# A change to a kernel

A Trainium2 kernel in Tile. Each change is traced through the code before it is run; then its result is given, and at the end why.

## The inputs

From the reference program:

~~~python
D_MODEL = 1024
BATCH = 1
SEQ = 2048
DEPTH = 1
CHUNK = 64
D_MIX = D_MODEL
EPS = 1e-6
NEG = -1e30
ATT_HEAD_DIM = 64
D_ATT = D_MIX // 4
ATT_HEADS = D_ATT // ATT_HEAD_DIM
ATT_LEFT_CHUNKS = 8
ATT_BAND = (ATT_LEFT_CHUNKS + 1) * CHUNK
MAX_REL = 128
N_REL = 2 * MAX_REL + 1
D_ML = D_MIX // 2
ML_HEADS = 4
ML_HEAD_DIM = D_ML // ML_HEADS
ML_CONV = 4
D_CONV = D_MIX - D_ATT - D_ML
CONV_WIDTH = 31
IN_SIZES = (D_ATT, D_ATT, D_ATT, D_ATT,
            D_ML, D_ML, D_ML, D_ML, D_ML,
            ML_HEADS, ML_HEADS,
            D_CONV, D_CONV, D_CONV)
D_IN = 4 * D_ATT + 5 * D_ML + 2 * ML_HEADS + 3 * D_CONV
kernel_name = "hybrid_chunk_attn_mlstm_conformer_conv"
_first_inputs = setup_inputs
_narrow_inputs = setup_inputs
~~~

The reference program's inputs, by name, type and shape:

~~~text
x: float32 [1, 2048, 1024]
norm_g: float32 [1, 1024]
w_in: float32 [1, 1024, 4360]
att_q_g: float32 [1, 64]
att_k_g: float32 [1, 64]
att_rel_bias: float32 [1, 4, 257]
ml_qk_conv_w: float32 [1, 4, 1024]
ml_qk_conv_b: float32 [1, 1024]
ml_b_i: float32 [1, 4]
ml_b_f: float32 [1, 4]
ml_out_g: float32 [1, 512]
cv_dw_w: float32 [1, 31, 256]
cv_dw_b: float32 [1, 256]
cv_ln_g: float32 [1, 256]
cv_ln_b: float32 [1, 256]
w_out: float32 [1, 1024, 1024]
~~~

## The kernel

This version passes the check below. Parts that the changes do not touch are left out, as marked.

~~~python
import collections
from contextlib import ExitStack
import concourse.bass as bass
import concourse.tile as tile
from concourse import mybir
from concourse.masks import make_identity
from concourse._compat import with_exitstack
F32 = mybir.dt.float32
F32R = mybir.dt.float32r
AF = mybir.ActivationFunctionType
ALU = mybir.AluOpType
AX = mybir.AxisListType
P = 128
S = 2048
D = 1024
TQ = 512
NQ = S // TQ
NB = TQ // P
KT = D // P
CS = 0.25 * 128.0 ** -0.5
# ... lines 21 to 31 stand in the diff
PLAN = ([("kv", TM, 8)] + [(f"c{a}{j}", CM, 2) for j in range(2) for a in "ba"]
# ... lines 33 to 42 stand in the diff
for _n, _k, _c in PLAN:
    PIECES[_n] = list(range(_at, _at + _c))
    _at += _c
NPIECE = _at
GATED = set(PIECES["qg"])
def order_of(q):
    return [f"out{i}" for i in range(8)] if q == NQ else (LATER if q else FIRST) + TAIL
LOG = None
@with_exitstack
def kernel_body(ctx: ExitStack, tc: tile.TileContext, x, xT, wp, wq, norm_g, qg, kg, bias, far,
                       mcw, mcb, gb, ml_g, cvw, cvb, ln_g, ln_b, out):
    nc = tc.nc
    PE, V, A, G = nc.tensor, nc.vector, nc.scalar, nc.gpsimd
    free = {"V": 0.0, "A": 0.0, "G": 0.0, "D": 0.0}
    wrote, read, grain = {}, {}, {}
    class Pool:
        def __init__(self, name, bufs, space=None):
            self.bufs, self.rings = bufs, {}
            self.pool = ctx.enter_context(tc.tile_pool(name=name, bufs=bufs, **({"space": space} if space else {})))
        def old(self, tag, bufs=None):
            ring = self.rings.get(tag, [])
            bufs = bufs or self.bufs
            return max([v for k, v in ends[ring[-bufs]].items()] + [0.0]) if len(ring) >= bufs else 0.0
        def tile(self, shape, dt, name, tag, bufs=None, cut=None, **k):
            t = self.pool.tile(shape, dt, name=name, tag=tag, **({"bufs": bufs} if bufs else {}), **k)
            n = t.tensor.name
            ends[n] = {"old": self.old(tag, bufs)}
            wrote[n, -1] = ends[n]["old"]
            if cut:
                grain[n] = cut
            self.rings.setdefault(tag, []).append(n)
            return t
    ends = collections.defaultdict(dict)
    const = Pool("const", 1)
    wpool = Pool("wpool", 2)
    dram = Pool("dram", 1, bass.MemoryType.DRAM)
    xpool = Pool("xpool", 2)
    io = Pool("io", 2)
    sl = Pool("sl", 2)
    sm = Pool("sm", 3)
    ps_mm = Pool("ps_mm", 2, bass.MemoryType.PSUM)
    ps_s = Pool("ps_s", 1, bass.MemoryType.PSUM)
    ps_t = Pool("ps_t", 2, bass.MemoryType.PSUM)
    ps_o = Pool("ps_o", 1, bass.MemoryType.PSUM)
    def ctile(shape, name, dt=F32):
# ... lines 88 to 102 stand in the diff
    mhalf = ctile([P, 16], "mhalf")
    G.memset(mhalf, -0.5)
    gx = ctile([P, KT], "gx")
# ... lines 106 to 120 left out
        dma(out=gqk, in_=qg.partition_broadcast(P))
        dma(out=kg_t, in_=kg.partition_broadcast(P))
        V.scalar_tensor_tensor(out=gqk, in0=gqk, scalar=0.125, in1=kg_t, op0=ALU.mult, op1=ALU.mult)
        dma(out=cvw_t, in_=cvw)
        V.tensor_scalar_mul(cvw_t, cvw_t, 0.5)
        dma(out=cvb_t, in_=cvb)
        dma(out=bias_t, in_=bias.rearrange("h p k -> p h k"))
        dma(out=far_t, in_=far.partition_broadcast(P))
        G.memset(bias_t[0:64, :, 192:256], NEG)
        dma(out=gb_t, in_=gb.partition_broadcast(P))
        dma(out=mcw_t, in_=mcw)
        dma(out=mcb_t, in_=mcb)
        dma(out=mlg, in_=ml_g)
        V.tensor_scalar_mul(mlg, mlg, 0.5)
        dma(out=lng, in_=ln_g)
        dma(out=lnb, in_=ln_b)
# ... lines 137 to 154 left out
    clk = {"t": 0.0, "tap": 0.0}
# ... lines 156 to 163 left out
        at = ap.offset % pitch
# ... lines 165 to 168 left out
    def busy(*aps):
        return max([max(read.get(k, 0.0), wrote.get(k, 0.0)) for ap in aps for k in keys(ap)]
                   + [wrote.get((ap.tensor.name, -1), 0.0) for ap in aps] + [0.0])
# ... lines 172 to 186 left out
    class Engine:
        def __init__(self, eng, key):
            self.eng, self.key = eng, key
        def __getattr__(self, name):
            fn = getattr(self.eng, name)
            def call(*a, **k):
                i = fn(*a, **k)
                aps = [v for v in a if isap(v)]
                out_ = [k["out"]] if "out" in k else aps[:1]
                aps = aps if "out" in k else aps[1:]
                acc = [k["accum_out"]] if isap(k.get("accum_out")) else []
# ... lines 198 to 217 left out
    V, A, G = Engine(V, "V"), Engine(A, "A"), Engine(G, "G")
    def dma(out, in_):
        start = max(clk["t"], rdy(in_), busy(out), free["D"])
        free["D"] = start + 4 * size(out) * out.shape[0] / 330e3
        was_read(in_, free["D"] + 1.0)
        was_written(out, free["D"] + 2.2)
        nc.sync.dma_start(out=out, in_=in_)
# ... lines 225 to 236 left out
    def mm(out_, lhsT, rhs, start, stop, share=1.0):
# ... lines 238 to 244 left out
    def spawn(gen, wait=0.0):
        c = {"g": gen, "r": clk["t"] + wait, "done": False}
        chains.append(c)
        return c
    def step(c):
        try:
            d = next(c["g"])
            c["r"] = clk["t"] + d if isinstance(d, (int, float)) else rdy(*d)
        except StopIteration:
            c["done"] = True
            chains.remove(c)
    def pace():
        while taps and free["V"] <= clk["t"] and clk["t"] - clk["tap"] >= TAP:
            clk["tap"] = clk["t"]
            fn, i = taps.pop(0)
            fn(i)
    def tick():
        for c in list(chains):
            if not c["done"] and c["r"] <= clk["t"]:
                step(c)
# ... lines 265 to 270 stand in the diff
                    if not c["done"]:
                        step(c)
                pace()
            else:
                t = min([c["r"] for c in chains] + ([until] if until is not None else []))
                if taps and free["V"] < t:
                    t = min(t, max(free["V"], clk["tap"] + TAP) + 0.01)
                stall(max(t, clk["t"] + 0.01), what)
                pace()
    def need(*aps, what=""):
        t = max([rdy(*aps)] + [wrote.get((ap.tensor.name, -1), 0.0) for ap in aps])
        if t > clk["t"]:
            wait_for(lambda: clk["t"] >= t, what or aps[0].tensor.name, t)
# ... lines 284 to 299 left out
    seq = [i for q, u in order for i in PIECES[u]]
# ... lines 301 to 303 left out
    st = {"raw": 0, "next": 0, "used": 0, "at": 0, "lag": 0}
    raws = {}
    late = []
    box = {}
    def cols(i):
        return 528 if i in GATED else 512
    ring = []
    def ring_free():
        return len(ring) < WB or ring[-WB]()
    def new_w(i, j):
        flat = wpool.tile([P, 1056], F32R, name=f"w_{i}", tag="w", bufs=WB)
# ... lines 315 to 331 stand in the diff
    def feeder():
        while st["next"] < len(seq):
            j = st["next"]
            i = seq[j]
            raw_fetch()
            while late and rdy(late[0][1]) <= clk["t"]:
                keep(*late.pop(0))
            if not ring_free():
                yield 0.1
            elif not fresh[j]:
# ... lines 342 to 345 left out
                dma(out=f(w), in_=f(kept[i]))
                ready[j] = w
                st["next"] += 1
            elif j not in raws or rdy(raws[j]) > clk["t"] or free["A"] > clk["t"] + 1.0:
                yield 0.1
            else:
                w = new_w(i, j)
                raw = raws.pop(j)
# ... lines 354 to 359 stand in the diff
    def spent(n=1):
        for _ in range(n):
            ready.pop(st["used"])
            st["used"] += 1
    def next_unit(name):
        q, u = order[st["at"]]
        assert u == name, (u, name)
        st["at"] += 1
        return u
    def piece(j):
        wait_for(lambda: j in ready, "piece")
        need(ready[j])
# ... lines 372 to 378 stand in the diff
        ps = ps_mm.tile([P, 512], F32, name=f"pmm_{u}", tag="mm")
# ... lines 380 to 387 stand in the diff
        n = 264 if gated else 512
        step_ = 2 if gated else 1
        j0 = st["used"]
        ps = ps_new(u)
        c = slice(b * P, (b + 1) * P)
        i = 0
        for k in range(KT):
            w = piece((st["used"] if b == NB - 1 else j0 + k // step_))
            w = w[:, :, (k % step_) * n:(k % step_ + 1) * n] if gated else w
            need(xt[:, :, k, c])
            for s_, m_ in PASS:
                mm(ps[:, 0:n], xt[:, s_, k, c], w[:, m_, :], i == 0, i == 3 * KT - 1)
# ... lines 400 to 404 left out
    def cm(xt, u, ks=None):
        next_unit(u)
        ps = ps_new(u)
        i = 0
        for k in range(KT):
            w = piece(st["used"]).rearrange("p a (k c) -> p a k c", k=4)
            if ks is not None:
                wait_for(lambda: k in ks, f"{u} k{k}")
            need(xt[:, :, k, :])
            for s_, m_ in PASS:
                mm(ps, w[:, s_, k % 4, :], xt[:, m_, k, :], i == 0, i == 3 * KT - 1)
                i += 1
                tick()
            if k % 4 == 3:
                spent()
        return ps
    def split_to(mt, k, src):
        A.copy(out=mt[:, 0, k, :], in_=src)
        yield (mt[:, 0, k, :],)
        V.tensor_tensor(out=mt[:, 1, k, :], in0=src, in1=f(mt[:, 0, k, :]), op=ALU.subtract)
    done = set()
    def x_first(xt):
        rs = sm.tile([P, NB], F32, name="xrs", tag="xrs", bufs=2)
        ss = sm.tile([P, 2 * NB], F32, name="xss", tag="xss", bufs=1)
        xs = [io.tile([P, D], F32, name="xs", tag="io", padded_shape=[P, 1056]) for _ in range(2)]
        big = io.tile([P, 2, D], F32, name="xbig", tag="og", bufs=1, cut=D)
        xs += [big[:, i, :] for i in range(2)]
        for b in range(NB):
# ... lines 433 to 439 stand in the diff
            t = xs[b]
            yield (t,)
# ... lines 442 to 454 stand in the diff
            for hk in range(2):
                yield from bank_wait()
                pt, pt_ = bank("pxt")
# ... lines 458 to 468 stand in the diff
                load_consts()
    def x_stat(q, rs):
        ss = sm.tile([P, NB], F32, name="xss4", tag="xss4", bufs=1)
        big = io.tile([P, 2, D], F32, name="xbig", tag="og", bufs=1, cut=D)
        for b in range(0, NB, 2):
            yield max(0.0, busy(big) - clk["t"])
            for i in range(2):
                dma(out=big[:, i, :], in_=x[q * TQ + (b + i) * P:q * TQ + (b + i + 1) * P, :])
            for i in range(2):
                t = big[:, i, :]
                while rdy(t) > clk["t"] or ps_s.old("s") > clk["t"]:
                    yield max(0.05, max(rdy(t), ps_s.old("s")) - clk["t"])
                dump = ps_s.tile([P, D], F32, name="pdump", tag="s")
                A.activation(out=dump, in_=t, func=AF.Square, accum_out=ss[:, b + i:b + i + 1])
        yield (ss,)
# ... lines 484 to 490 stand in the diff
        yield from bank_wait()
# ... lines 492 to 506 stand in the diff
                t = xk[k - 2]
                yield (t, rb)
                yield max(0.0, busy(xt[:, 0, k - 2, :]) - clk["t"])
# ... lines 510 to 544 stand in the diff
    def do_kv(q, xt):
        next_unit("kv")
        cs = []
        for b in range(NB):
# ... lines 549 to 558 stand in the diff
        yield from norm_heads(raw, "q")
# ... lines 560 to 583 stand in the diff
        pend = []
        items = []
        qc = None
        att = [spawn(scores(q, items, pend)), spawn(attend(q, pend, ao))]
# ... lines 588 to 593 stand in the diff
        qb = q * NB + b
        n = min(qb + 1, 5)
# ... lines 596 to 604 left out
        pss = ps_s.tile([P, 1024], F32, name="pss", tag="s")
        o_ = off
        for (c_, w_) in pieces:
# ... lines 608 to 614 stand in the diff
        if n == 5:
            V.memset(pss[64:128, off:off + 64], NEG)
        if lo:
            nf = sm.tile([P, 1], F32, name="nf", tag="nf")
            V.tensor_tensor_reduce(out=pr[:, 0:lo], in0=pss[:, off:off + lo],
# ... lines 620 to 622 left out
        V.tensor_tensor_reduce(out=pr[:, lo:nk], in0=pss[:, off + lo:off + nk],
                               in1=bias_t[:, h, 256 - nk + lo:256],
                               scale=-1.0, scalar=first, op0=ALU.add, op1=ALU.min, accum_out=nm)
        return pr, nm, n, qb
    def scores(q, items, pend):
        for i in range(4 * NB):
            while not items or len(pend) >= DEPTH:
# ... lines 630 to 639 stand in the diff
            spawn(soft(entry, pr[:, 0:n * P], nm, li))
    def soft(entry, pr, nm, li):
        yield (nm, pr)
        A.activation(out=pr, in_=pr, func=AF.Exp, scale=-1.0, bias=nm, accum_out=li)
        yield (li, pr)
        V.reciprocal(out=li, in_=li)
        V.tensor_scalar(out=pr, in0=pr, scalar1=li, scalar2=None, op0=ALU.mult)
        entry["ok"] = True
    def attend(q, pend, ao):
        pair = []
        for i in range(4 * NB):
            while not pend or not pend[0]["ok"]:
                yield 0.15
            e = pend[0]
            pr, n, qb, b_, h_ = e["pr"], e["n"], e["qb"], e["b"], e["h"]
# ... lines 655 to 661 stand in the diff
                yield from bank_wait()
                pt, pt_ = bank("ptp")
                for t in range(a0, a1):
                    tp(pt[:, t - a0, :], pr[:, t * P:(t + 1) * P])
                if eng is A:
                    A.copy(out=pT[:, a0:a1, :], in_=pt[:, 0:a1 - a0, :])
                else:
# ... lines 669 to 674 stand in the diff
                for t in range(n):
                    for hh in range(2):
# ... lines 677 to 682 stand in the diff
    def do_v(q, xt, vt):
        next_unit("v")
        for b in range(NB):
            ps = tm(xt, "v", b)
            A.copy(out=vt[:, :, b, 0:128], in_=ps.rearrange("p (h c) -> p h c", h=4))
            ps_done(ps)
    def gates(q, gt, FR, dd, cols, dec):
        fr = gt[:, 4:8, :].rearrange("p h b -> p (h b)")
        z = sm.tile([P, 16], F32, name="gz_", tag="gz_", bufs=1)
        z2 = sm.tile([P, 16], F32, name="gz2", tag="gz2", bufs=1)
        pp = sm.tile([P, 16], F32, name="gpp", tag="gpp", bufs=1)
        V.tensor_scalar(out=z, in0=fr, scalar1=-1.0, scalar2=None, op0=ALU.mult)
        V.tensor_tensor(out=z, in0=z, in1=fr, op=ALU.min)
        A.activation(out=z, in_=z, func=AF.Exp)
        yield (z,)
        V.tensor_scalar(out=z2, in0=z, scalar1=2.0, scalar2=None, op0=ALU.add)
        V.reciprocal(out=z2, in_=z2)
        V.tensor_tensor(out=z, in0=z, in1=z2, op=ALU.mult)
        V.tensor_tensor(out=z2, in0=z, in1=z, op=ALU.mult)
        V.tensor_scalar(out=pp, in0=z2, scalar1=1.0 / 17, scalar2=None, op0=ALU.mult)
        for j in (15, 13, 11, 9, 7, 5, 3):
            V.scalar_tensor_tensor(out=pp, in0=pp, scalar=1.0 / j, in1=z2, op0=ALU.add, op1=ALU.mult)
        V.scalar_tensor_tensor(out=pp, in0=pp, scalar=1.0, in1=z, op0=ALU.add, op1=ALU.mult)
        V.tensor_scalar(out=z, in0=fr, scalar1=0.0, scalar2=None, op0=ALU.min)
# ... lines 707 to 717 stand in the diff
        V.tensor_tensor_scan(out=rb, data0=rf, data1=zrow, initial=0.0, op0=ALU.add, op1=ALU.add)
        V.tensor_tensor(out=rc, in0=rc, in1=rb, op=ALU.subtract)
        V.tensor_tensor_scan(out=rcm, data0=rc, data1=rc, initial=NEG, op0=ALU.max, op1=ALU.max)
        yield (rcm, rb)
        yield from bank_wait()
        pt, pt_ = bank("ptr")
        tp(pt[0:1, 0, 0:NR], rcm[:, 127:128], NR)
        tp(pt[0:1, 0, NR:2 * NR], rb[:, 127:128], NR)
        row = sm.tile([1, 5, NR], F32, name="row", tag="row", bufs=1)
        V.tensor_copy(out=row[:, 0:2, :], in_=pt[0:1, 0, 0:2 * NR].rearrange("p (a b) -> p a b", a=2))
# ... lines 728 to 735 left out
        V.tensor_copy(out=m0.rearrange("p (h b) -> p h b", h=4), in_=mst[:, :, 0:NB])
        nx = row[:, 4, :]
        V.tensor_tensor(out=nx, in0=row[:, 0, :], in1=m0, op=ALU.max)
        V.tensor_scalar(out=nx, in0=nx, scalar1=-1.0, scalar2=None, op0=ALU.mult)
        dr = row[:, 2, :]
        V.tensor_tensor(out=dr, in0=m0, in1=nx, op=ALU.add)
        A.activation(out=dr, in_=dr, func=AF.Exp)
        yield (row,)
        dma(out=dd, in_=dr)
        dma(out=dec, in_=dd[0, :].partition_broadcast(P))
        yield from bank_wait()
        pt, pt_ = bank("ptc")
        tp(pt[0:NR, 0, 0:1], m0, 1)
        tp(pt[0:NR, 0, 1:2], nx, 1)
# ... lines 750 to 756 stand in the diff
        A.activation(out=rf, in_=rc, func=AF.Exp, bias=col[:, 1:2])
        yield (R2,)
        dma(out=FR, in_=R2)
        V.tensor_tensor(out=rb, in0=R2[:, 0, :], in1=rb, op=ALU.subtract)
        A.activation(out=rb, in_=rb, func=AF.Exp)
        yield (R,)
        yield from bank_wait()
        pt, pt_ = bank("ptw")
        for i, r in enumerate((rc, rf, rb)):
# ... lines 766 to 771 stand in the diff
    def do_o(q, xt):
        next_unit("o")
        og = io.tile([P, NB, 512], F32, name="og", tag="og", bufs=1, cut=P)
        for b in range(NB):
            ps = tm(xt, "o", b)
            A.activation(out=og[:, b, :], in_=ps, func=AF.Tanh, scale=0.5)
            ps_done(ps)
# ... lines 779 to 788 stand in the diff
        for j in range(3):
            V.scalar_tensor_tensor(out=acc, in0=raw[:, j:j + 512], scalar=mcw_t[:, i, j:j + 1], in1=acc,
                                   op0=ALU.mult, op1=ALU.add)
        G.tensor_copy(out=mch[:, i, :], in_=raw[:, 512:515])
        yield (acc,)
# ... lines 794 to 806 stand in the diff
        yield (dt, cols)
        for b in range(NB):
            V.scalar_tensor_tensor(out=dt[:, b, :], in0=dt[:, b, :], scalar=cols[:, 0, h, b:b + 1],
# ... lines 810 to 816 stand in the diff
        yield (k2,)
        yield from bank_wait()
        pk, pk_ = bank("pk")
        for b in range(NB):
            tp(pk[:, b, :], k2[:, b * P:(b + 1) * P])
        V.tensor_tensor(out=kw, in0=pk, in1=cols[:, 1, h, :].unsqueeze(2).to_broadcast([P, NB, P]),
                        op=ALU.mult)
        shut(pk_)
        while "q2" not in hb or "og" not in box:
            yield 0.5
        q2 = hb["q2"]
        og = box["og"]
        yield (q2, dt, iw)
        yield from bank_wait()
        pS, pS_ = bank("pS")
        for b in range(NB):
            c = slice(b * P, (b + 1) * P)
            mm(pS[:, b, :], k2[:, c], q2[:, c], True, True)
        V.scalar_tensor_tensor(out=dt, in0=pS, scalar=CS, in1=dt, op0=ALU.mult, op1=ALU.mult)
# ... lines 836 to 842 stand in the diff
            c = slice(b * P, (b + 1) * P)
            vv = vt[:, h, b, :]
            yield (dt, iw, kw, cst[h])
            while ps_o.old("o") > clk["t"] or rdy(dt, iw, kw, cst[h]) > clk["t"]:
                yield max(0.05, max(ps_o.old("o"), rdy(dt, iw, kw, cst[h])) - clk["t"])
            pp = ps_o.tile([P, 2, 256], F32, name="pp", tag="o")
            pu, ph = pp[:, 0, :], pp[:, 1, :]
            mm(pu[:, 0:129], kw[:, b, :], vv, True, True)
            mm(ph[:, 0:129], dt[:, b, :], vv, True, False)
            mm(ph[:, 0:129], iw[:, c], cst[h], False, True)
            V.scalar_tensor_tensor(out=cst[h], in0=cst[h], scalar=dec[:, h * NB + b:h * NB + b + 1],
                                   in1=pu[:, 0:129], op0=ALU.mult, op1=ALU.add)
            rd = sm.tile([P, 1], F32, name="rd", tag="rd")
            em = cols[:, 2, h, b:b + 1]
            V.tensor_scalar(out=rd, in0=ph[:, 128:129], scalar1=-1.0, scalar2=em, op0=ALU.mult, op1=ALU.max)
            V.scalar_tensor_tensor(out=rd, in0=ph[:, 128:129], scalar=em, in1=rd, op0=ALU.max, op1=ALU.max)
            V.reciprocal(out=rd, in_=rd)
            hm = og[:, b, hs]
# ... lines 861 to 867 stand in the diff
        yield (rs,)
        for b in range(NB):
            A.activation(out=og[:, b, hs], in_=og[:, b, hs], func=AF.Copy, scale=rs[:, b:b + 1])
        hb["want"] = True
        while ("z", h) not in box:
            yield 0.3
        yield (og[:, :, hs],)
        yield from bank_wait()
        pt, pt_ = bank("pto")
        for b in range(NB):
            tp(pt[:, b, :], og[:, b, hs])
        gz = box.pop(("z", h))
        V.scalar_tensor_tensor(out=gz, in0=pt.rearrange("p a b -> p (a b)"), scalar=mlg[:, h:h + 1], in1=gz,
                               op0=ALU.mult, op1=ALU.mult)
        shut(pt_)
# ... lines 883 to 904 stand in the diff
        ua = io.tile([P, 1056], F32, name="cvu", tag="io", cut=544)
        u = ua[:, 0:544]
        acc = ua[:, 544:1056]
# ... lines 908 to 913 stand in the diff
            A.activation(out=acc, in_=u[:, CW - 1:CW + 511], func=AF.Identity, scale=cvw_t[:, j, CW - 1:CW],
                         bias=cvb_t[:, j:j + 1])
            yield (acc,)
            taps.extend([(tap, i) for i in range(CW - 1)])
            box["taps", j] = True
        def tap(i):
            V.scalar_tensor_tensor(out=acc, in0=u[:, i:i + 512], scalar=cvw_t[:, j, i:i + 1], in1=acc,
                                   op0=ALU.mult, op1=ALU.add)
        spawn(first())
        return acc, u
    def ln_chain(convs, mt):
# ... lines 925 to 931 left out
        for b in range(NB):
            yield from bank_wait()
# ... lines 934 to 942 left out
            rs = sm.tile([P, 1], F32, name="brs", tag="brs")
# ... lines 944 to 948 left out
        for j in range(2):
            while ("cz", j) not in box:
                yield 0.3
            yield (y[0], y[1])
            yield from bank_wait()
# ... lines 954 to 958 left out
            A.activation(out=t, in_=pt, func=AF.Tanh, scale=lng[:, j:j + 1], bias=lnb[:, j:j + 1])
            A.activation(out=u, in_=pt, func=AF.Identity, scale=lng[:, j:j + 1], bias=lnb[:, j:j + 1])
# ... lines 961 to 972 stand in the diff
        ps_done(ps)
        box[key] = t
    def att_gate(g, ps, ao):
# ... lines 976 to 1000 stand in the diff
    init_state()
    xks = None
    lnc = None
    for q in range(NQ):
        convs, heads, att, kdeps, gc = [], [], [], [], None
        for u in order_of(q):
            if u == "cb0" and q + 1 < NQ:
                nrs = sm.tile([P, NB], F32, name="xrs", tag="xrs", bufs=2)
                box["stat"] = spawn(x_stat(q + 1, nrs))
            if u.startswith("out"):
                out_unit(int(u[3:]))
            elif u == "kv":
                kdeps = do_kv(q, xt)
            elif u[:2] == "cb":
                if lnc:
                    wait_for(lambda: lnc["done"])
                convs.append(do_conv(q, xt, int(u[2]), xks))
            elif u == "qg":
                gt = sm.tile([P, 8, NB], F32, name="gt", tag="gt", bufs=1)
                ao = io.tile([P, 2, TQ], F32, name="ao", tag="ao", bufs=1)
                att = do_qg(q, xt, gt, ao, kdeps)
                cols_ = sm.tile([P, 3, 4, NB], F32, name="cols", tag="cols", bufs=2)
                dec = sm.tile([P, 4 * NB], F32, name="dec", tag="dec", bufs=2)
                FR = dram.tile([4 * NB, 2, P], F32, name="fr", tag="fr", bufs=2)
                dd = dram.tile([1, 4 * NB], F32, name="dd", tag="dd", bufs=2)
                gc = spawn(gates(q, gt, FR, dd, cols_, dec))
            elif u == "v":
                vt = io.tile([P, 4, NB, 129], F32, name="vt", tag="vt", bufs=1)
                G.memset(vt.rearrange("p h b c -> p (h b) c")[:, :, 128:129], 1.0)
                do_v(q, xt, vt)
            elif u == "o":
                if "stat" in box:
                    st_ = box.pop("stat")
                    wait_for(lambda: st_["done"], "stat")
                box["og"] = do_o(q, xt)
            elif u[:2] == "mk":
                h = int(u[2])
                if h == 0:
                    box["mT"] = (xtile(f"mT_{q}"), q, set())
                heads.append(do_head(q, xt, h, vt, gc, cols_, dec, FR, heads[-1] if heads else None))
                if h == 3:
                    lnc = spawn(ln_chain(convs, box["mT"]))
            elif u[0] == "z":
                hb = heads[int(u[1])]
                wait_for(lambda: "want" in hb, u)
                step(spawn(gate(cm(xt, u), "gz", ("z", int(u[1])))))
            elif u[:2] == "cz":
                step(spawn(gate(cm(xt, u), "cz", (u[:2], int(u[2])))))
            elif u[:2] == "az":
# ... lines 1050 to 1062 stand in the diff
def _columns():
    import numpy as np
    o = np.cumsum([0, 256, 256, 256, 256, 512, 512, 512, 512, 512, 4, 4, 256, 256, 256])
    aq, ak, av, az, mq, mk, mv, mo, mz, mi, mf, ca, cb, cz = (int(v) for v in o[:14])
    r = np.arange
    c = {"kv": r(ak, ak + 512), "qg": np.concatenate([r(aq, aq + 256), r(mi, mi + 8)]), "v": r(mv, mv + 512),
         "o": r(mo, mo + 512)}
    for h in range(4):
        for n, b in (("mk", mk), ("mq", mq), ("z", mz)):
# ... lines 1072 to 1076 left out
def kernel(**inputs):
# ... lines 1078 to 1087 left out
    wp = np.zeros((NPIECE, P, 512), np.float32)
    for n, kind, _ in PLAN:
        w = w_out[:, :, P * int(n[3:]):P * int(n[3:]) + P] if n.startswith("out") else w_in[:, :, sel[n]]
        if n == "qg":
            wq = w.reshape(4, 2, P, 264).transpose(0, 2, 1, 3).reshape(4, P, 528)
# ... lines 1093 to 1118 left out
    for name, a in arrays.items():
        a = np.ascontiguousarray(a)
        feed[f"in_{name}"] = a
        args.append(nc.dram_tensor(f"in_{name}", a.shape, _mybir.dt.from_np(a.dtype),
                                   kind="ExternalInput").ap())
    args.append(nc.dram_tensor("out_0", (D, S), F32, kind="ExternalOutput").ap())
# ... lines 1125 to 1128 left out
~~~

## The check

Each version is built for the chip and then run in the instruction-level simulator with its race detector on. The run must end, and the outputs must be finite and agree with the reference within bounds. A version can fail by a data race, a semaphore race, a deadlock, NaN or inf, wrong values, a read of memory that it has not written, or a refusal by the build. The simulator fills memory that was never written with NaN and refuses most reads of bytes that still belong to an earlier tile. Tile gives a tile its slot at its first write; tiles of one tag take their slots in the order in which the code first writes them, while other ready work may be reordered; a deadlock over slots is found when the kernel is built. The race detector takes semaphore waits and drains, with what follows from them, as order. Queue order serves between TensorE's matmuls and transposes, except in the row-tile case below; on another engine it does not order a compute instruction's write after an earlier compute instruction's read, whatever the distance. It also counts as data races, when nothing orders them, two engines on one PSUM bank and 32-partition quadrant, reads included; two matmuls from different row tiles of one tiling mode into one bank and quadrant; and two Pool instructions in which different Q7 cores both read or both write the same 16 partitions, the cores being counted from each operand's start partition. A wait on an engine's compute instruction covers its earlier compute instructions. Most reads of SBUF or PSUM bytes last written under another tensor's name are refused, padding included.

## Change 1, to the kernel above

~~~diff
--- before.py
+++ after.py
@@ -21,11 +21,11 @@
 EPS = 1e-6
 NEG = -1e30
 CW = 31
-WB = 12
-LAG = 5
-XB, HB, AB, MB = 5, 4, 2, 1
-PTB, QSB, PRB = 2, 1, 3
+WB = 10
+LAG = 4
 DEPTH = 3
+SLOTS = {"X": (5, 512), "W": (4, 528), "H": (5, 512), "A": (2, 512), "M": (1, 516), "Q": (1, 768), "B": (2, 256), "R": (3, 640),
+         "T": (2, 640)}
 TAP = 1.2
 SEM = 0.12
 TM, CM = "tm", "cm"
@@ -33,10 +33,10 @@
         + [("qg", TM, 4), ("v", TM, 8), ("o", TM, 8)]
         + [(f"{n}{h}", CM, 2) for n in ("mk", "mq", "z") for h in range(4)]
         + [(f"{n}{j}", CM, 2) for n in ("az", "cz") for j in range(2)] + [(f"out{i}", CM, 2) for i in range(8)])
-FIRST = ["kv", "cb0", "ca0", "cb1", "ca1", "qg", "v", "o"]
-LATER = ["out0", "out1", "out2", "cb0", "ca0", "out3", "kv", "out4", "cb1", "ca1", "qg", "out5", "v", "out6", "o",
-         "out7"]
-TAIL = ["mk0", "mq0", "mk1", "mq1", "z0", "mk2", "mq2", "z1", "mk3", "mq3", "z2", "az0", "az1", "z3", "cz0", "cz1"]
+FIRST = ["kv", "cb0", "ca0", "cb1", "ca1", "qg", "v", "mk0", "mq0", "o", "mk1", "mq1"]
+LATER = ["out0", "out1", "out2", "cb0", "ca0", "out3", "kv", "out4", "cb1", "ca1", "qg", "out5", "v", "mk0", "mq0", "o",
+         "out6", "mk1", "mq1", "out7"]
+TAIL = ["z0", "mk2", "mq2", "z1", "mk3", "mq3", "z2", "az0", "az1", "z3", "cz0", "cz1"]
 KIND = {n: k for n, k, _ in PLAN}
 PIECES = {}
 _at = 0
@@ -88,15 +88,35 @@
         return const.tile(shape, dt, name=name, tag=name)
     def f(ap):
         return ap.bitcast(F32)
-    def slot(name, n, dt=F32, tag="H"):
-        return sl.tile([P, n], dt, name=name, tag=tag, bufs={"X": XB, "H": HB, "A": AB, "M": MB}[tag],
-                       padded_shape=[P, 516 if tag == "M" else 512])
+    in_use = {t: [] for t in SLOTS}
+    def can(tag):
+        u = in_use[tag]
+        return len(u) < SLOTS[tag][0] or u[-SLOTS[tag][0]] is None
+    def slot(name, n, dt=F32, tag="X"):
+        assert can(tag), (name, tag)
+        bufs, words = SLOTS[tag]
+        t = sl.tile([P, n], dt, name=name, tag=tag, bufs=bufs, padded_shape=[P, words])
+        in_use[tag].append(t.tensor.name)
+        return t
+    def drop(*aps):
+        for ap in aps:
+            for u in in_use.values():
+                if ap.tensor.name in u:
+                    u[u.index(ap.tensor.name)] = None
+    def take(name, n, dt=F32, tag="X"):
+        while not can(tag):
+            yield 0.1
+        return slot(name, n, dt, tag)
+    def grab(name, n, dt=F32, tag="X"):
+        wait_for(lambda: can(tag), f"slot {name}")
+        return slot(name, n, dt, tag)
     def xtile(name):
         return xpool.tile([P, 2, KT, TQ], F32R, name=name, tag="xT", cut=TQ)
     ident_0 = slot("ident_0", P)
     make_identity(nc, ident_0)
     ident_r = ctile([P, P], "ident_r", F32R)
     V.tensor_copy(out=ident_r, in_=ident_0)
+    drop(ident_0)
     ident = f(ident_r)
     ones = ctile([P, P], "ones")
     G.memset(ones, 1.0)
@@ -265,6 +285,7 @@
         pace()
     def wait_for(cond, what="", until=None):
         while not cond():
+            assert clk["t"] < 4000.0, what
             run = [c for c in chains if c["r"] <= clk["t"]]
             if run:
                 for c in run:
@@ -315,17 +336,15 @@
         ring.append(lambda: j < st["used"] and (not fresh[j] or i in kept))
         return flat[:, 0:2 * cols(i)].rearrange("p (a c) -> p a c", a=2)
     def raw_fetch():
-        while st["raw"] < min(len(seq), st["next"] + st["lag"]) and ring_free():
+        while st["raw"] < min(len(seq), st["next"] + st["lag"]):
             j = st["raw"]
             if fresh[j]:
-                flat = wpool.tile([P, 1056], F32, name=f"rw_{j}", tag="w", bufs=WB, cut=528)
-                ring.append(lambda: st["next"] > j + 1)
-                for a in range(2):
-                    i = seq[j + a]
-                    raw = flat[:, a * 528:a * 528 + cols(i)]
-                    dma(out=raw, in_=wq[i - PIECES["qg"][0]] if i in GATED else wp[i])
-                    raws[j + a] = raw
-            st["raw"] += 2
+                if not can("W"):
+                    return
+                i = seq[j]
+                raws[j] = slot(f"rw_{j}", cols(i), tag="W")
+                dma(out=raws[j], in_=wq[i - PIECES["qg"][0]] if i in GATED else wp[i])
+            st["raw"] += 1
     def keep(i, w):
         kept[i] = dram.tile([P, 2, cols(i)], F32R, name=f"wk_{i}", tag=f"wk_{i}")
         dma(out=f(kept[i]), in_=f(w))
@@ -354,6 +373,7 @@
                 (V.tensor_copy if j < 8 and j % 2 else A.copy)(out=w[:, 0], in_=raw)
                 (V if j < 8 and j % 2 == 0 else G).tensor_tensor(out=w[:, 1], in0=raw, in1=f(w[:, 0]),
                                                                  op=ALU.subtract)
+                drop(raw)
                 ready[j] = w
                 late.append((i, w))
                 st["next"] += 1
@@ -372,7 +392,7 @@
         return ready[j]
     held = []
     def ps_new(u):
-        wait_for(lambda: len(held) < 2, f"evac before {u}")
+        wait_for(lambda: len(held) < 2 or held[-2] is None, f"evac before {u}")
         t = ps_mm.old("mm")
         if t > clk["t"]:
             wait_for(lambda: clk["t"] >= t, f"evac before {u}", t)
@@ -380,8 +400,7 @@
         held.append(ps.tensor.name)
         return ps
     def ps_done(ps):
-        assert held[0] == ps.tensor.name
-        held.pop(0)
+        held[held.index(ps.tensor.name)] = None
     PASS = ((0, 0), (0, 1), (1, 0))
     def tm(xt, u, b):
         gated = u == "qg"
@@ -433,7 +452,7 @@
             dma(out=xs[b], in_=x[b * P:(b + 1) * P, :])
             if b == 0:
                 dma(out=gx, in_=norm_g)
-            st["lag"] = (4, 6, 8, 8)[b]
+            st["lag"] = (2, 3, 4, 4)[b]
             raw_fetch()
         st["lag"] = LAG
         for b in range(NB):
@@ -442,13 +461,15 @@
             dump = ps_s.tile([P, D], F32, name="pdump", tag="s")
             A.activation(out=dump[:, 0:512], in_=t[:, 0:512], func=AF.Square, scale=1.0 / 32,
                          accum_out=ss[:, 2 * b:2 * b + 1])
-            V.scalar_tensor_tensor(out=slot("xsq", 512), in0=t[:, 512:D], scalar=1.0 / D, in1=t[:, 512:D],
+            sq = yield from take("xsq", 512)
+            drop(sq)
+            V.scalar_tensor_tensor(out=sq, in0=t[:, 512:D], scalar=1.0 / D, in1=t[:, 512:D],
                                    op0=ALU.mult, op1=ALU.mult, accum_out=ss[:, 2 * b + 1:2 * b + 2])
             G.tensor_scalar(out=rs[:, b:b + 1], in0=ss[:, 2 * b:2 * b + 1], scalar1=ss[:, 2 * b + 1:2 * b + 2],
                             scalar2=EPS, op0=ALU.add, op1=ALU.add)
             G.tensor_tensor(out=rs[:, b:b + 1], in0=rs[:, b:b + 1], in1=mhalf[:, 0:1], op=ALU.pow)
             yield (rs,)
-            dg = slot("dg", 512, tag="X")[:, 0:P]
+            dg = yield from take("dg", P)
             A.activation(out=dg, in_=ident, func=AF.Copy, scale=rs[:, b:b + 1])
             yield (dg,)
             c = slice(b * P, (b + 1) * P)
@@ -458,11 +479,13 @@
                 for k in range(4):
                     mm(pt[:, k, :], t[:, (4 * hk + k) * P:(4 * hk + k + 1) * P], dg, True, True)
                 ks = slice(4 * hk, 4 * hk + 4)
-                xb = slot("xb", 512, tag="X").rearrange("p (a b) -> p a b", a=4)
+                xb = (yield from take("xb", 512)).rearrange("p (a b) -> p a b", a=4)
                 V.tensor_tensor(out=xb, in0=pt, in1=gx[:, ks].unsqueeze(2).to_broadcast([P, 4, P]), op=ALU.mult)
                 shut(pt_)
                 A.copy(out=xt[:, 0, ks, c], in_=xb)
                 V.tensor_tensor(out=xt[:, 1, ks, c], in0=xb, in1=f(xt[:, 0, ks, c]), op=ALU.subtract)
+                drop(xb)
+            drop(dg)
             done.add((0, b))
             if b == 1:
                 yield 0.1
@@ -484,7 +507,7 @@
         rsqrt(rs, ss, 1.0 / D, EPS, NB)
         done.add(("rs", q))
     def x_next(q, xt, rs, lnc, ks):
-        dg = slot("dg", 512, tag="A").rearrange("p (a b) -> p a b", a=4)
+        dg = (yield from take("dg", 512, tag="A")).rearrange("p (a b) -> p a b", a=4)
         for i in range(NB):
             A.activation(out=dg[:, i, :], in_=ident, func=AF.Copy, scale=rs[:, i:i + 1])
         yield (dg,)
@@ -492,15 +515,14 @@
         pr, pr_ = bank("prs")
         for b in range(NB):
             mm(pr[:, b, :], ones, dg[:, b, :], True, True)
-        rb = slot("rb", 512, tag="A")
+        rb = yield from take("rb", 512, tag="A")
         A.copy(out=rb, in_=pr.rearrange("p a b -> p (a b)"))
         shut(pr_)
+        drop(dg)
         xk = []
         for k in range(KT + 2):
             if k < KT:
-                while k > 2 and not lnc["done"]:
-                    yield 0.2
-                xk.append(slot("xk", 512, tag="X"))
+                xk.append((yield from take("xk", 512)))
                 yield max(0.0, busy(xk[-1]) - clk["t"])
                 dma(out=xk[-1], in_=xT[k * P:(k + 1) * P, q * TQ:(q + 1) * TQ])
             if k > 1:
@@ -510,35 +532,40 @@
                 V.scalar_tensor_tensor(out=t, in0=t, scalar=gx[:, k - 2:k - 1], in1=rb, op0=ALU.mult, op1=ALU.mult)
                 yield (t,)
                 yield from split_to(xt, k - 2, t)
+                drop(t)
                 ks.add(k - 2)
+        drop(rb)
     def norm_heads(raw, name):
-        sq = slot(name + "s", 256, tag="X")
+        sq = yield from take(name + "s", 256)
         A.activation(out=sq, in_=raw, func=AF.Square)
         yield (sq,)
         ss = sm.tile([P, 4], F32, name=name + "ss", tag="ass")
         V.tensor_reduce(out=ss, in_=sq.rearrange("p (h d) -> p h d", d=64), axis=AX.X, op=ALU.add)
+        drop(sq)
         rs = sm.tile([P, 4], F32, name=name + "rs", tag="ars")
         rsqrt(rs, ss, 1.0 / 64, EPS, 4)
         yield (rs,)
         n3 = raw.rearrange("p (h d) -> p h d", d=64)
         V.tensor_tensor(out=n3, in0=n3, in1=rs.unsqueeze(2).to_broadcast([P, 4, 64]), op=ALU.mult)
     def k_chain(q, b, ps):
-        raw = sl.tile([P, 256], F32, name="kr", tag="qkr")
+        raw = yield from take("kr", 256, tag="B")
         A.copy(out=raw, in_=ps[:, 0:256])
         A.copy(out=vR[:, (q * NB + b) % 8, :], in_=ps[:, 256:512])
         ps_done(ps)
         yield from norm_heads(raw, "k")
         n3 = raw.rearrange("p (h d) -> p h d", d=64)
         yield (raw,)
-        stk = slot("kstk", 512, F32R, "X").rearrange("p (a b) -> p a b", a=4)
+        stk = (yield from take("kstk", 512, F32R)).rearrange("p (a b) -> p a b", a=4)
         A.copy(out=stk[:, :, 0:64], in_=n3)
         yield (stk,)
         V.tensor_tensor(out=stk[:, :, 64:128], in0=n3, in1=f(stk[:, :, 0:64]), op=ALU.subtract)
+        drop(raw)
         yield (stk,)
         yield from bank_wait()
         pt, pt_ = bank("ptk", F32R)
         for h in range(4):
             tp(pt[:, h, :], stk[:, h, :])
+        drop(stk)
         pos = (q * NB + b) % 8
         A.copy(out=kT[:, :, pos * P:(pos + 1) * P], in_=pt)
         shut(pt_)
@@ -549,10 +576,11 @@
             if not q:
                 wait_for(lambda: (q, b) in done, f"x{b}")
             cs.append(spawn(k_chain(q, b, tm(xt, "kv", b))))
+            step(cs[-1])
             tick()
         return cs
     def q_chain(q, b, ps, gt, items, deps):
-        raw = sl.tile([P, 256], F32, name="qr", tag="qkr")
+        raw = yield from take("qr", 256, tag="B")
         A.copy(out=raw, in_=ps[:, 0:256])
         V.tensor_tensor(out=gt[:, :, b], in0=ps[:, 256:264], in1=gb_t, op=ALU.add)
         ps_done(ps)
@@ -560,24 +588,26 @@
         n3 = raw.rearrange("p (h d) -> p h d", d=64)
         V.tensor_tensor(out=n3, in0=n3, in1=gqk.unsqueeze(1).to_broadcast([P, 4, 64]), op=ALU.mult)
         yield (raw,)
-        stk = sl.tile([P, 4, 192], F32R, name="qstk", tag="qstk", bufs=QSB)
+        stk = (yield from take("qstk", 768, F32R, "Q")).rearrange("p (a b) -> p a b", a=4)
         A.copy(out=stk[:, :, 0:64], in_=n3)
         yield (stk,)
         V.tensor_tensor(out=stk[:, :, 64:128], in0=n3, in1=f(stk[:, :, 0:64]), op=ALU.subtract)
         V.tensor_copy(out=stk[:, :, 128:192], in_=f(stk[:, :, 0:64]))
+        drop(raw)
         yield (stk,)
         while not all(c["done"] for c in deps) or len(items) > 5:
             yield 0.3
         qT = []
         for v_ in range(2):
+            t = (yield from take(f"qT{v_}", 512, F32R)).rearrange("p (a b) -> p a b", a=4)
             yield from bank_wait()
-            t = slot(f"qT{v_}", 512, F32R, "X").rearrange("p (a b) -> p a b", a=4)
             pt, pt_ = bank("ptq", F32R)
             for h in range(4):
                 tp(pt[:, h, :], stk[:, h, 64 * v_:64 * v_ + P])
             A.copy(out=t, in_=pt)
             shut(pt_)
             qT.append(t)
+        drop(stk)
         items.extend([(b, h, qT) for h in range(4)])
     def do_qg(q, xt, gt, ao, kdeps):
         next_unit("qg")
@@ -588,6 +618,7 @@
         for b in range(NB):
             ps = tm(xt, "qg", b)
             qc = spawn(q_chain(q, b, ps, gt, items, list(kdeps) + ([qc] if qc else [])))
+            step(qc)
             tick()
         return att
     def att_s(q, b, h, qT):
@@ -608,7 +639,7 @@
             for v_ in range(2):
                 mm(pss[:, o_:o_ + w_], qT[v_][:, h, :], kT[:, h, c_:c_ + w_], v_ == 0, v_ == 1)
             o_ += w_
-        pr = sl.tile([P, 640], F32, name="pr", tag="pr", bufs=PRB)
+        pr = slot("pr", 640, tag="R")
         nm = sm.tile([P, 1], F32, name="nm", tag="nm")
         lo = max(0, nk - 256)
         first = -NEG
@@ -630,10 +661,12 @@
                 yield 0.2
             b, h, qT = items[0]
             yield (qT[0], qT[1])
-            while ps_s.old("s") > clk["t"]:
+            while ps_s.old("s") > clk["t"] or not can("R"):
                 yield max(0.05, ps_s.old("s") - clk["t"])
             items.pop(0)
             pr, nm, n, qb = att_s(q, b, h, qT)
+            if h == 3:
+                drop(*qT)
             li = sm.tile([P, 1], F32, name="li", tag="li", bufs=4)
             entry = {"pr": pr, "n": n, "qb": qb, "b": b, "h": h, "ok": False}
             pend.append(entry)
@@ -655,7 +688,7 @@
             if h_ == 0:
                 po_ = ps_o.tile([P, 2, P], F32, name="po", tag="po")
             yield (pr,)
-            pT = sl.tile([P, 5, P], F32, name="pT", tag="pT", bufs=PTB)
+            pT = (yield from take("pT", 640, tag="T")).rearrange("p (a b) -> p a b", a=5)
             for (a0, a1, eng) in ((0, min(n, 3), A), (3, n, V)):
                 if a1 <= a0:
                     continue
@@ -669,6 +702,7 @@
                     V.tensor_copy(out=pT[:, a0:a1, :], in_=pt[:, 0:a1 - a0, :])
                 shut(pt_)
             pend.pop(0)
+            drop(pr)
             pair.append(pT)
             if h_ % 2:
                 yield (pair[0], pair[1])
@@ -677,6 +711,7 @@
                         c = (h_ - 1 + hh) * 64
                         mm(po_[64 * hh:64 * hh + 64, h_ // 2, :], vR[:, (qb + 1 - n + t) % 8, c:c + 64],
                            pair[hh][:, t, :], t == 0, t == n - 1, share=0.5)
+                drop(*pair)
                 pair.clear()
             if h_ == 3:
                 A.copy(out=ao[:, :, b_ * P:(b_ + 1) * P], in_=po_)
@@ -707,11 +742,13 @@
         V.scalar_tensor_tensor(out=fr, in0=pp, scalar=-2.0, in1=z, op0=ALU.mult, op1=ALU.add)
         NR = 4 * NB
         yield (fr,)
+        R_ = yield from take("R", 512)
+        R2_ = yield from take("R2", 256)
         yield from bank_wait()
         pt, pt_ = bank("ptg")
         tp(pt[0:NR, 0, :], gt[:, 0:4, :].rearrange("p h b -> p (h b)"))
         tp(pt[0:NR, 1, :], fr)
-        R = sm.tile([NR, 4, P], F32, name="R", tag="R", bufs=1)
+        R = R_[0:NR, :].rearrange("p (a b) -> p a b", a=4)
         V.tensor_copy(out=R[:, 0:2, :], in_=pt[0:NR, 0:2, :])
         shut(pt_)
         rc, rf, rb, rcm = (R[:, i, :] for i in range(4))
@@ -750,7 +787,7 @@
         col = sm.tile([NR, 2], F32, name="col", tag="col", bufs=1)
         V.tensor_copy(out=col, in_=pt[0:NR, 0, 0:2])
         shut(pt_)
-        R2 = sm.tile([NR, 2, P], F32, name="R2", tag="R2", bufs=1)
+        R2 = R2_[0:NR, :].rearrange("p (a b) -> p a b", a=2)
         V.tensor_scalar(out=R2[:, 0, :], in0=rcm, scalar1=col[:, 0:1], scalar2=-1.0,
                         op0=ALU.max, op1=ALU.mult)
         A.activation(out=R2[:, 1, :], in_=R2[:, 0, :], func=AF.Exp, bias=col[:, 0:1])
@@ -766,6 +803,7 @@
             tp(pt[:, 0, i * NR:(i + 1) * NR], r, NR)
         V.tensor_copy(out=cols, in_=pt[:, 0, 0:3 * NR].rearrange("p (a h b) -> p a h b", a=3, h=4))
         shut(pt_)
+        drop(R_, R2_)
     def plus_one(t):
         yield (t,)
         V.tensor_scalar(out=t, in0=t, scalar1=1.0, scalar2=None, op0=ALU.add)
@@ -779,10 +817,10 @@
             spawn(plus_one(og[:, b, :]))
         return og
     def conv_silu(ps, i, hb, key):
-        raw = slot("mraw", 516, tag="M")
+        raw = yield from take("mraw", 516, tag="M")
         G.tensor_copy(out=raw[:, 0:3], in_=mch[:, i, :])
         A.copy(out=raw[:, 3:515], in_=ps)
-        acc = slot("macc", 512, tag="A")
+        acc = yield from take("macc", 512, tag="A")
         A.activation(out=acc, in_=ps, func=AF.Identity, scale=mcw_t[:, i, 3:4], bias=mcb_t[:, i:i + 1])
         ps_done(ps)
         yield (raw, acc)
@@ -794,13 +832,15 @@
         A.activation(out=raw[:, 0:512], in_=acc, func=AF.Tanh, scale=0.5)
         yield (raw,)
         V.scalar_tensor_tensor(out=acc, in0=raw[:, 0:512], scalar=1.0, in1=acc, op0=ALU.add, op1=ALU.mult)
+        drop(raw)
         hb[key] = acc
     def head_chain(q, h, hb, vt, gc, cols, dec, FR, before):
-        while not gc["done"] or before and "free" not in before:
-            yield 0.5
+        while not gc["done"] or before and "dt" not in before:
+            yield 0.3
         yield (FR,)
-        iw = slot("iw", TQ)
-        dt = slot("dt", TQ).rearrange("p (a b) -> p a b", a=4)
+        iw = yield from take("iw", TQ, tag="H")
+        dt = (yield from take("dt", TQ, tag="H")).rearrange("p (a b) -> p a b", a=4)
+        hb["dt"] = True
         yield max(0.0, busy(iw, dt) - clk["t"])
         for v_, t in ((0, dt), (1, iw.rearrange("p (a b) -> p a b", a=4))):
             dma(out=t, in_=FR[h * NB:(h + 1) * NB, v_, :].partition_broadcast(P))
@@ -810,7 +850,7 @@
                                    in1=mask, op0=ALU.add, op1=ALU.min)
         yield (dt,)
         A.activation(out=dt, in_=dt, func=AF.Exp)
-        kw = slot("kw", TQ).rearrange("p (a b) -> p a b", a=4)
+        kw = (yield from take("kw", TQ, tag="H")).rearrange("p (a b) -> p a b", a=4)
         while "k2" not in hb:
             yield 0.5
         k2 = hb["k2"]
@@ -836,7 +876,7 @@
         shut(pS_)
         V.scalar_tensor_tensor(out=iw, in0=q2, scalar=CS, in1=iw, op0=ALU.mult, op1=ALU.mult)
         ss = sm.tile([P, NB], F32, name="mss", tag="mss")
-        hb["taken"] = True
+        drop(k2, q2)
         mt = box["mT"]
         hs = slice(h * P, (h + 1) * P)
         for b in range(NB):
@@ -861,7 +901,7 @@
             V.scalar_tensor_tensor(out=hm, in0=ph[:, 0:128], scalar=rd, in1=hm, op0=ALU.mult, op1=ALU.mult)
             yield (hm,)
             A.activation(out=kw[:, b, :], in_=hm, func=AF.Square, accum_out=ss[:, b:b + 1])
-        hb["free"] = True
+        drop(iw, dt, kw)
         rs = sm.tile([P, NB], F32, name="mrs", tag="mrs")
         yield (ss,)
         rsqrt(rs, ss, 1.0 / P, 4.0 * EPS, NB)
@@ -883,22 +923,17 @@
         yield (gz,)
         k = h if h < 3 else 5
         yield from split_to(mt[0], k, gz)
+        drop(gz)
         mt[2].add(k)
     def do_head(q, xt, h, vt, gc, cols, dec, FR, before):
         hb = {}
         hb["c"] = spawn(head_chain(q, h, hb, vt, gc, cols, dec, FR, before))
-        ps = cm(xt, f"mk{h}")
-        if before:
-            wait_for(lambda: "taken" in before, "k slot")
-        a = spawn(conv_silu(ps, 4 + h, hb, "k2"))
-        step(a)
-        ps = cm(xt, f"mq{h}")
-        wait_for(lambda: a["done"], "q slot")
-        step(spawn(conv_silu(ps, h, hb, "q2")))
+        step(spawn(conv_silu(cm(xt, f"mk{h}"), 4 + h, hb, "k2")))
+        step(spawn(conv_silu(cm(xt, f"mq{h}"), h, hb, "q2")))
         return hb
     def do_conv(q, xt, j, ks=None):
         pb = cm(xt, f"cb{j}", ks)
-        t = slot("cvt", 512, tag="X")
+        t = grab("cvt", 512)
         A.activation(out=t, in_=pb, func=AF.Tanh, scale=0.5)
         ps_done(pb)
         pa = cm(xt, f"ca{j}")
@@ -908,6 +943,7 @@
         G.tensor_copy(out=u[:, 0:CW - 1], in_=cvh[:, j, :])
         V.scalar_tensor_tensor(out=u[:, CW - 1:CW + 511], in0=t, scalar=1.0, in1=pa, op0=ALU.add, op1=ALU.mult)
         ps_done(pa)
+        drop(t)
         def first():
             yield (u,)
             G.tensor_copy(out=cvh[:, j, :], in_=u[:, 512:512 + CW - 1])
@@ -961,12 +997,14 @@
             shut(pt_)
             yield (t, u)
             V.scalar_tensor_tensor(out=t, in0=t, scalar=1.0, in1=u, op0=ALU.add, op1=ALU.mult)
-            V.scalar_tensor_tensor(out=t, in0=t, scalar=0.5, in1=box.pop(("cz", j)), op0=ALU.mult, op1=ALU.mult)
+            cz = box.pop(("cz", j))
+            V.scalar_tensor_tensor(out=t, in0=t, scalar=0.5, in1=cz, op0=ALU.mult, op1=ALU.mult)
+            drop(cz)
             yield (t,)
             yield from split_to(mt[0], 6 + j, t)
             mt[2].add(6 + j)
     def gate(ps, name, key):
-        t = slot(name, 512, tag="X")
+        t = yield from take(name, 512)
         A.activation(out=t, in_=ps, func=AF.Tanh, scale=0.5)
         yield (t,)
         V.scalar_tensor_tensor(out=t, in0=t, scalar=1.0, in1=ps, op0=ALU.add, op1=ALU.mult)
@@ -976,25 +1014,32 @@
         yield from gate(ps, "az", ("az", g))
         t = box.pop(("az", g))
         V.scalar_tensor_tensor(out=ao[:, g, :], in0=t, scalar=0.5, in1=ao[:, g, :], op0=ALU.mult, op1=ALU.mult)
+        drop(t)
         yield (ao,)
         mt = box["mT"]
         yield from split_to(mt[0], 3 + g, ao[:, g, :])
         mt[2].add(3 + g)
-    def finish(i, ps, xr, q):
+    def finish(i, ps, q):
+        while ("xr", q, i) not in box:
+            yield 0.1
+        xr = box.pop(("xr", q, i))
+        yield (xr,)
         V.tensor_tensor(out=xr, in0=ps, in1=xr, op=ALU.add)
         ps_done(ps)
         yield (xr,)
         dma(out=out[i * P:(i + 1) * P, q * TQ:(q + 1) * TQ], in_=xr)
+        drop(xr)
     def out_unit(i):
-        if i + 1 < KT:
-            fetch_x(i + 1)
+        fetch_x(i)
         ps = cm(box["mt"][0], f"out{i}", box["mt"][2])
-        step(spawn(finish(i, ps, box["xr"].pop(0), box["mt"][1])))
+        step(spawn(finish(i, ps, box["mt"][1])))
     def fetch_x(i):
-        q = box["mt"][1]
-        xr = slot("xr", 512)
+        spawn(fetching(i, box["mt"][1]))
+    def fetching(i, q):
+        xr = yield from take("xr", 512)
+        yield max(0.0, busy(xr) - clk["t"])
         dma(out=xr, in_=xT[i * P:(i + 1) * P, q * TQ:(q + 1) * TQ])
-        box.setdefault("xr", []).append(xr)
+        box["xr", q, i] = xr
     xt = xtile("xT_0")
     spawn(x_first(xt))
     spawn(feeder())
@@ -1050,13 +1095,11 @@
                 if u == "az0":
                     wait_for(lambda: all(c["done"] for c in att), "attention")
                 step(spawn(att_gate(int(u[2]), cm(xt, u), ao)))
-        wait_for(lambda: all("free" in hb for hb in heads), "heads")
         box["mt"] = box["mT"]
         if q + 1 < NQ:
             xt = xtile(f"xT_{q + 1}")
             xks = set()
             spawn(x_next(q + 1, xt, nrs, lnc, xks))
-        fetch_x(0)
     for u in order_of(NQ):
         out_unit(int(u[3:]))
     wait_for(lambda: not chains, "end")
~~~

### Trace

**Step 1. The hunks in order.**
- Constants: `WB` 12 to 10, `LAG` 5 to 4, and a `SLOTS` table of rings X, W, H, A, M, Q, B, R, T.
- Order: `mk0 mq0` now stand before `o`, and `mk1 mq1` follow it. In `LATER` the sequence is `v, mk0, mq0, o, out6, mk1, mq1, out7`.
- `slot/can/drop/take/grab`: a ring book for each tag. The default tag becomes X.
- `wait_for` gains an assert at 4000.
- Raw weights move from tag `w` to tag W, one piece each.
- `ps_new/ps_done` allow evacuation out of order.
- `x_first`, `x_next`, `norm_heads`, `k_chain`, `q_chain` and attend: `take` plus `drop`; scores polls `can("R")` and drops `qT`.
- `gates`: R and R2 become X slots, sliced to 16 partitions.
- `conv_silu`, `head_chain`, `do_head`, `do_conv`, `ln_chain`, the gates of z/az/cz, `finish` and `fetching`: the waits on "taken" and "free" go, and `take` and drops replace them, with a wait on "dt" in `head_chain`.
- Main loop: the "heads" wait and `fetch_x(0)` go.

**Step 2. Space.** Per partition, W adds 4*2112 = 8448, H adds 2048, `w` loses 2*4224 = 8448, and `sm` R and R2 lose 3072. X, A, M, Q, B, R and T keep 10240, 4096, 2080, 3072, 2048, 7680 and 5120 bytes. The net is -1024 bytes, so it fits wherever the old one did.

**Step 3. Does the ring book bound live tiles?** `len(u) < n or u[-n] is None` is tested before each append, so every entry older than the last n is None. At most n tiles are live if each drop follows the last access. `drop(sq)` precedes its write, but no yield stands between them. `drop(*qT)` at h == 3 follows the last `att_s`. `drop(*pair)` follows the last product, and `drop(k2, q2)` follows both the `pS` products and the `iw` update. `drop(iw, dt, kw)` follows the last Square. None comes early.

**Step 4. Raw weights.** With `LAG` 4, raws cover `next .. next+3`, which is four W slots. `drop(raw)` comes after both readers. Widths `cols(i)` are 512 or 528, within 528 words. A tm unit keeps 8 pieces until b = 3, and 10 slots hold them. Once its piece is used, `ring[-10]` waits only for `keep`, which the feeder runs on each pass. No stall is found here.

**Step 5. PSUM tag "mm".** `held[-2] is None` means the tile two back is evacuated, which matches two buffers. For tiles a, b, c: c needs a done, and d needs b done. This bound holds.

**Step 6. Rings H and A.** Head 0 takes iw0, dt0, then kw0; head 1 may slip in iw1 and dt1. That gives [iw0, dt0, iw1, dt1, kw0]. kw1 waits for iw0, which head 0 drops. Head 2 starts only after z0, whose `want` follows head 0's drop, and kw1 has been polling since. In A, mk1 waits for head 0's `drop(k2, q2)`, which needs nothing from mk1. Neither ring closes a cycle.

**Step 7. Ring X.** R, R2, qT, gz, cz, xr and xk share five slots. A chain that holds one and waits for a second could be shut out if four others came between. Retries come every 0.1, so this needs an unlucky order; the printed lines neither prove nor exclude it.

**Step 8. Removed head waits.** Does `vt`, with one buffer, get rewritten while head 3 still reads it? z3 waits for `"want" in hb`, set after all `vt` uses, and the next `v` comes later. `mT_{q+1}` is named at mk0, but its first writer runs after z0, past `out7`; out units read `box["mt"]`, still the old pair. Both are safe.

**Step 9. The move of `o`.** Who provides `og` to head 0? The wait is `while "q2" not in hb or "og" not in box`, then `og = box["og"]`. The setter is `box["og"] = do_o(q, xt)`, which stores only when all four b are done. At q = 0 the key is absent, so head 0 waits properly. At q = 1 the key still holds q = 0's tile: no printed line pops it, and the old order set it anew before mk0. The check no longer guards anything from q = 1 on.

**Step 10. Does head 0 reach that line before `do_o` returns?** Between the end of qg and that return stand out5 (24 products), v (96), mk0 and mq0 (48) and o (96). `do_o` alone gives 96 products with ticks after mq0, at least about 20 us. k2 and q2 need only a short chain after their products. Gates need two X slots, small operations and a few DMAs of about 2 us each. The product timing and the scalar chain are partly left out, so exact clocks cannot be formed. Over q = 1, 2 and 3 an arrival inside that window is likely.

**Step 11. What follows from the stale tile.** Head 0 of q = 1 reads and writes `og[:, b, hs]` of q = 0, then transposes it after z0. Tag `og` has one buffer, shared with `xbig`. `x_stat(2)` writes `xbig` at cb0 of q = 1, and the new `og` comes after it. The slot must be released by the old `og`, whose last accessor is now head 0 of q = 1.

The accesses in code order are then:
- new `og` needs the `xbig` slot, hence the old `og`'s release;
- the old `og`'s release needs `tp(pt[:, b, :], og[:, b, hs])` and the update before it, and in code these lie beyond z0;
- z0's products write "mm" tiles later than those of `do_o`;
- those tiles need `A.activation(out=og[:, b, :], in_=ps ...)` done, which writes the new `og`.

The trace waits for `("z", 0)` before that transpose, but PE may be reordered. Is the cycle real without it? The same head's `hm` update precedes `want`, and the transposes write a `ps_t` bank whose first writes stay in code order. Later users of that tag come behind it, and earlier ones need z0's neighbours evacuated. The gate product chain, mk1 and mq1 all wait on "mm" tiles behind `do_o`'s. Between them the old `og` cannot be released before work that needs the new one. Were a schedule to exist, head 0's values would be wrong for q = 1.

**Step 12. Weighing.** Rings, space, PSUM turns and drops hold. The decisive place is the key `"og"` that survives a block while mk0 and mq0 now precede `o`. If head 0 arrives early, a one-slot tag is claimed while its old tile has later accessors, and the build should find a slot deadlock before any value is compared. Second in rank are wrong values from the same stale tile, and third is the X ring's exclusion of a second take. It passes only if the modelled clock always brings head 0 to the check after `do_o` returns. The forecast is a deadlock over slots.

Verdict before the run: it deadlocks (chance of passing: 36 in 100).

### Result

The version deadlocked.

~~~text
DeadlockException: Deadlock detected!
Tile xbig_3058 (needed by I-3060, InstDMACopy from kernel.py::244) is waiting for a slot of tag 'og' of pool 'io' (bufs=1); all of that tag's slots are held by og_1678.
Tile vt_6565 (needed by I-6566, InstMemset from kernel.py::213) is waiting for a slot of tag 'vt' (without tag= or offset=, a tile's tag is its name) of pool 'io' (bufs=1); all of that tag's slots are held by vt_3812.
Tile cvu_5914 (needed by I-5915, InstTensorCopy from kernel.py::213) is waiting for a slot of tag 'io' of pool 'io' (bufs=2); all of that tag's slots are held by cvu_3145, cvu_3518.
Tile qstk_3869 (needed by I-3870, InstTensorCopy from kernel.py::213) is waiting for a slot of tag 'Q' of pool 'sl' (bufs=1); all of that tag's slots are held by qstk_3670.
Tile w_38_4694 (needed by I-4695, InstDMACopy from kernel.py::244) is waiting for a slot of tag 'w' of pool 'wpool' (bufs=10); all of that tag's slots are held by w_28_4124, w_29_4129, w_30_4135, w_31_4146, w_32_4162, w_33_4186, w_34_4265, w_35_4341, w_80_4386, w_81_4405.
Tile mraw_4891 (needed by I-4892, InstTensorCopy from kernel.py::213) is waiting for a slot of tag 'M' of pool 'sl' (bufs=1); all of that tag's slots are held by mraw_4845.
Tile pmm_o_4595 (needed by I-4596, InstMatmult from kernel.py::260) is waiting for a slot of tag 'mm' of pool 'ps_mm' (bufs=2); all of that tag's slots are held by pmm_o_4403, pmm_o_4509.
If the tiles on a line above must be live at the same time, raise bufs= for their tag or give some of them another tag.
  line 1168, in kernel: with _tile.TileContext(nc) as tc:
~~~

## Trying a fix

Steps 9 and 11 found it: box["og"] survives its block. Head 0 of the second block keeps og_1678, so xbig_3058 gets no slot, and pmm_o_4595 waits behind pmm_o_4403 and pmm_o_4509. The key must go once z3 has shown all heads past it.

~~~diff
--- before.py
+++ after.py
@@ -1096,4 +1096,5 @@
                     wait_for(lambda: all(c["done"] for c in att), "attention")
                 step(spawn(att_gate(int(u[2]), cm(xt, u), ao)))
+        box.pop("og")
         box["mt"] = box["mT"]
         if q + 1 < NQ:
~~~

Each later block now starts without the key, so its head 0 polls until do_o stores the new tile, as in the first block. Only the previous block's heads then use the old tile, all before the next xbig. No space is added. Head 0 now waits with its A and H slots held, but o needs neither ring. Left are a hidden fault in the X ring and the order of plus_one against the head's first use. Chance of passing: 77 in 100.

The patched version read memory that it had not written, or went out of bounds.

~~~text
RuntimeError: Attempt to read data for sbuf tensor gt_737 (id: 131) accessed memory that's partially uninitialized
~~~

### A second try, on top of the first

The first fault is gone: the build finds no slot deadlock, and a fault that it hid now shows. The message names gt_737, read while partly unwritten. Each q_chain writes one column group, gt[:, :, b]. Before the change the copies came before any yield; now take("qr", 256, tag="B") comes first, and B has two slots. Chain b = 3 can still poll for one when gates is spawned and emits its reads of gt[:, 4:8, :], since a write not yet emitted delays nothing. One repair is to make gates wait until all NB groups are issued; doing it there keeps the products running. The other chains that take first are awaited by done flags, box keys or PSUM turns. Head 0 has a related gap: it may touch og before plus_one has been issued, so it now waits for those chains too.

~~~diff
--- before.py
+++ after.py
@@ -584,4 +584,5 @@
         A.copy(out=raw, in_=ps[:, 0:256])
         V.tensor_tensor(out=gt[:, :, b], in0=ps[:, 256:264], in1=gb_t, op=ALU.add)
+        done.add(("gt", q, b))
         ps_done(ps)
         yield from norm_heads(raw, "q")
@@ -723,4 +724,6 @@
             ps_done(ps)
     def gates(q, gt, FR, dd, cols, dec):
+        while not all(("gt", q, b) in done for b in range(NB)):
+            yield 0.1
         fr = gt[:, 4:8, :].rearrange("p h b -> p (h b)")
         z = sm.tile([P, 16], F32, name="gz_", tag="gz_", bufs=1)
@@ -815,5 +818,5 @@
             A.activation(out=og[:, b, :], in_=ps, func=AF.Tanh, scale=0.5)
             ps_done(ps)
-            spawn(plus_one(og[:, b, :]))
+            box["plus"] = box.get("plus", []) + [spawn(plus_one(og[:, b, :]))]
         return og
     def conv_silu(ps, i, hb, key):
@@ -863,5 +866,5 @@
                         op=ALU.mult)
         shut(pk_)
-        while "q2" not in hb or "og" not in box:
+        while "q2" not in hb or "og" not in box or not all(c["done"] for c in box["plus"]):
             yield 0.5
         q2 = hb["q2"]
~~~

The reads of gt now follow all four writes in code order, so the tile is whole and Tile orders the engines. The q chains need B, Q, X and the attention, none of which needs gates, so the wait closes no cycle. The plus_one chains take no slot. The later start of gates shifts the modelled clock, so the X ring or a left-out reader could still fail; the message names only gt_737. Chance of passing: 77 in 100.

The patched version passed the check.

The first run confirms that `box.pop("og")` alone ends the slot deadlock; the second passes, in simulation and not on a chip. The patch cures both faults and keeps the new order. It gives up head 0's early use of a finished `og` group. The `plus_one` wait was never run alone, so it is not proven. That chain b = 3 was the late one is likely, not shown. The second cause's list omits `hb` keys and `ks`, which also guard chains.

## Why change 1 failed

The rule that a tag's tiles are first written in code order comes from the check's statement. Before the change `o` preceded `mk0`, so the key was always fresh when head 0 tested it.

The first message does not name the rest of the cycle; likely `x_stat`'s `pdump`, which waits for `xbig`, shares the one-slot tag `"s"` with the scores' `pss`. Later `pss` tiles queue behind it, then `pr` and the `ptp` banks, and head 0's banks in `ps_t` behind those. The body of `bank` is left out, so that last link is inferred. Popping the key after `z3` is late enough, since the four z units have waited for each head's `want`.

The second fault has another rule: Tile orders only accesses that the code has issued, so a reader issued before the first writer of its tile's bytes reads unwritten bytes. Before the change each q chain wrote its `gt` group in its first step, ahead of `gates`. Flags in `done` restore that.

On a chip. The build stops while the instructions are being ordered, so no program exists and nothing reaches a chip.

The trace in hindsight. The deadlock forecast was right. Step 9 decided it, with "The check no longer guards anything". Step 11 found the right tile, but of the transpose and "the update before it" it says "in code these lie beyond z0", which is false for the update: it precedes `hb["want"] = True`, for which z0 waits, as the step later admits. Its closing through "mm" is asserted; it missed `pdump` holding back `pss`. Step 4's "A tm unit keeps 8 pieces" is false for `qg`, which has 4. The result, likely, settles step 10's doubt: head 0 arrived early. Step 7's doubt did not come true in the patched version. The trace did not ask what a `take` before a write does to a reader spawned later, so it missed the read of `gt`, which was not among its ranked outcomes.

To carry over. When units are reordered around a presence test on a shared dictionary key, check in the second iteration, not only the first, that the key was removed or set anew before the test. Then follow the stale tile's tag, whatever its number of slots, and the tiles first written from its successor, those in PSUM included. Where a wait is put before a chain's first write, look for each reader that counted on that write being issued at once.
